# A change to a kernel

A Trainium2 kernel in raw Bass. Each change is traced through the code before it is run; then its result is given, and at the end why.

## The inputs

From the reference program:

~~~python
D_MODEL = 1024
BATCH = 1
SEQ = 256
DEPTH = 2
N_MEM = 256
BRANCH_WIDTH = 512
N_BRANCH = 3
MLA_HEADS = 8
MLA_NOPE = 64
MLA_ROPE = 32
MLA_QK = MLA_NOPE + MLA_ROPE
MLA_V = BRANCH_WIDTH // MLA_HEADS
Q_RANK = 384
KV_RANK = 256
ROPE_THETA = 10000.0
Q_BLOCK = 128
SG_CHUNK = 128
SG_GROUPS = 4
SG_WIDTH = BRANCH_WIDTH
X_HEADS = 4
X_HEAD_DIM = BRANCH_WIDTH // X_HEADS
D_FF = 2688
N_EXPERTS = 8
TOP_K = 2
D_FF_EXPERT = 3584
N_DENSE = (DEPTH + 1) // 2
N_MOE = DEPTH // 2
EPS = 1e-6
P_DQ = Q_RANK
P_DKV = KV_RANK
P_KR = MLA_ROPE
P_SG = 2 * SG_WIDTH
P_XQ = X_HEADS * X_HEAD_DIM
P_GATE = N_BRANCH * D_MODEL
P_TOTAL = P_DQ + P_DKV + P_KR + P_SG + P_XQ + P_GATE
SPLITS = [P_DQ, P_DQ + P_DKV, P_DQ + P_DKV + P_KR, P_DQ + P_DKV + P_KR + P_SG,
          P_DQ + P_DKV + P_KR + P_SG + P_XQ]
kernel_name = 'hybrid_mla_sgmlp_mem_moe_encoder'
~~~

The reference program's inputs, by name, type and shape:

~~~text
x: float32 [1, 256, 1024]
mem: float32 [1, 256, 1024]
positions: int32 [1, 256]
g_mix: float32 [2, 1024]
w_in: float32 [2, 1024, 5280]
g_q: float32 [2, 384]
g_kv: float32 [2, 256]
w_uq: float32 [2, 384, 768]
w_uk: float32 [2, 256, 512]
w_uv: float32 [2, 256, 512]
g_sg: float32 [2, 512]
w_s: float32 [2, 4, 128, 128]
b_s: float32 [2, 4, 128]
g_mem: float32 [1024]
w_mkv: float32 [2, 1024, 1024]
w_br: float32 [2, 3, 512, 1024]
b_gate: float32 [2, 3, 1024]
w_out: float32 [2, 1024, 1024]
g_ffn: float32 [2, 1024]
dense_w1: float32 [1, 1024, 2688]
dense_w3: float32 [1, 1024, 2688]
dense_w2: float32 [1, 2688, 1024]
w_router: float32 [1, 1024, 8]
moe_w1: float32 [1, 8, 1024, 3584]
moe_w3: float32 [1, 8, 1024, 3584]
moe_w2: float32 [1, 8, 3584, 1024]
g_final: float32 [1024]
~~~

## The kernel

This version passes the check below. Parts that the changes do not touch are left out, as marked.

~~~python
from contextlib import ExitStack
import numpy as np
import concourse.bass as bass
from concourse import mybir
F32 = mybir.dt.float32
F32R = mybir.dt.float32r
I32 = mybir.dt.int32
U32 = mybir.dt.uint32
ALU = mybir.AluOpType
ACT = mybir.ActivationFunctionType
AX_X = mybir.AxisListType.X
P = 128
CAP = 128
# ... lines 14 to 19 left out
HALF = 512
# ... lines 21 to 23 left out
    def __init__(self, bank, use, per=0):
        self.bank, self.use, self.per = bank, use, per
def plan_psum(depth, heads, x_heads, fcd, nblk):
    groups, used, turn = {}, [0] * 8, [0]
    def take(name, bank=None, among=(0, 1, 2, 3, 6, 7)):
        if bank is None:
            bank = among[turn[0] % len(among)]
            turn[0] += 1
        used[bank] += 1
        groups[name] = Group(bank, used[bank])
# ... lines 34 to 36 left out
    for l in range(depth):
# ... lines 38 to 71 left out
        if l % 2 == 0:
            for c in range(fcd):
                for n in range(4 if c == MEM_AT else 0):
                    take(("nT", 3 * l + 3, n), among=(0, 1, 2, 3))
                take(("up", l, c), among=(0, 1, 2, 3))
            for n in range(4):
                take(("y", l, n), bank=4 + n)
            turn[0] = 0
        else:
# ... lines 81 to 88 stand in the diff
                inside.append(("e1", b, 2 * (b % 2)))
# ... lines 90 to 99 stand in the diff
            for name, n, bank in inside:
                groups[name, n].per = used[bank] - start[bank]
    return groups
def mixer_steps(heads, x_heads):
    steps = []
    fill = [(n, d) for n in (1, 2) for d in range(8)]
    for i in range(x_heads + 2):
        if i < x_heads:
            steps.append(("ms", i))
# ... lines 109 to 115 left out
    for kind in ("qT", "kT"):
# ... lines 117 to 127 left out
def build(nc, x, mem, positions, g_mix, w_in, g_q, g_kv, w_uq, w_uk, w_uv, g_sg, w_s, b_s, g_mem,
          w_mkv, w_br, b_gate, w_out, g_ffn, dense_w1, dense_w3, dense_w2, w_router, moe_w1, moe_w3,
          moe_w2, g_final, out):
    DEPTH, D, PT = w_in.shape
    SEQ = x.shape[1]
    QR, KVR = g_q.shape[1], g_kv.shape[1]
    SG = g_sg.shape[1]
    G = w_s.shape[1]
    NBR, BW = w_br.shape[1], w_br.shape[2]
    NOPE, ROPE, H, XH = 64, 32, 8, 4
    QK = NOPE + ROPE
    FD, FE, NE = dense_w1.shape[2], moe_w1.shape[3], moe_w1.shape[1]
    T, KD = SEQ // P, D // P
    KB = BW // P
    FCD, FCM = FD // P, FE // P
    BD, BM = 2, 4
    ND, NM = -(-FCD // BD), FCM // BM
# ... lines 145 to 149 left out
    JOBS = NE * (-(-SEQ // CAP))
# ... lines 151 to 153 left out
    with ExitStack() as ctx:
        def sb(name, shape, dt=F32):
            return ctx.enter_context(nc.sbuf_tensor(name, shape, dt))
        def sem(name):
            return ctx.enter_context(nc.semaphore(name))
# ... lines 159 to 164 left out
        x_sb = sb("x_sb", [P, T, D])
        hn = sb("hn", [P, T, D])
        hT = [sb(f"hT_{i}", [P, KD, SEQ], F32R) for i in ("hi", "lo")]
        mT = [sb(f"mT_{i}", [P, KD, SEQ], F32R) for i in ("hi", "lo")]
        yT = [sb(f"yT_{i}", [P, 2, KB, SEQ], F32R) for i in ("hi", "lo")]
        cqkv = sb("cqkv", [P, T, QR + KVR + ROPE])
        cT = sb("cT", [P, 5, SEQ])
        sgv = sb("sgv", [P, T * SG])
        qxT = sb("qxT", [P, XH, SEQ])
        mkT = sb("mkT", [P, XH, SEQ])
        mv = sb("mv", [P, T, BW])
        pbuf = sb("pbuf", [P, T * D])
# ... lines 177 to 183 stand in the diff
        half_gate = sb("half_gate", [P, DEPTH * NBR * KD])
        inv_freq = sb("inv_freq", [P, ROPE // 2])
        pos_i = sb("pos_i", [P, T], I32)
# ... lines 187 to 198 left out
        wrt = sb("wrt", [P, KD, NE])
        logits = sb("logits", [P, T, NE])
        top_v = sb("top_v", [P, T, 8])
        top_i = sb("top_i", [P, T, 8], U32)
        top_f = sb("top_f", [P, T, 8])
# ... lines 204 to 212 stand in the diff
        q_sb = scratch[:, 0:T * H * QK].rearrange("p (t h d) -> p t h d", t=T, h=H)
        k_sb = scratch[:, 1536:1536 + T * H * QK].rearrange("p (t h d) -> p t h d", t=T, h=H)
        v_sb = scratch[:, 3072:3072 + T * BW].rearrange("p (t c) -> p t c", t=T)
        qT = scratch[:, 4096:4096 + H * SEQ].rearrange("p (h s) -> p h s", h=H)
        kT = scratch[:, 6144:6144 + H * SEQ].rearrange("p (h s) -> p h s", h=H)
        prob = pbuf[:, 0:2 * T * SEQ].rearrange("p (n t s) -> p n t s", n=2, t=T)
        probT = pbuf[:, 2 * T * SEQ:].rearrange("p (n t s) -> p n t s", n=2, t=T)
        junk, pT_flat = pbuf[:, 0:2 * HALF], pbuf[:, 2 * HALF:]
        uT = junk.rearrange("p (g s) -> p g s", g=G)
# ... lines 222 to 232 left out
        gated_tmp = sgv[:, 0:2 * SEQ].rearrange("p (n s) -> p n s", n=2)
        vec_rows = sgv[0:n_vec, 0:P]
        gain_rows = cqkv[0:KD, 0, 0:P]
        silu_d = junk.rearrange("p (n s) -> p n s", n=4)
        g32_d = pT_flat[:, 0:2 * SEQ].rearrange("p (n s) -> p n s", n=2)
        gated_d = [v[:, :, 0:BD, :] for v in yT]
        silu_m = junk.rearrange("p (n s) -> p n s", n=2)
# ... lines 240 to 253 stand in the diff
                        ("kv", DEPTH * 2), ("sg", DEPTH * G), ("gate", DEPTH * NBR * KD)):
            c_of[name] = at
# ... lines 256 to 271 left out
        consts = sem("consts")
# ... lines 273 to 275 left out
        squares = sem("squares")
        hn_ready = sem("hn_ready")
# ... lines 278 to 289 left out
        silu_ready = sem("silu_ready")
        gap_ready = sem("gap_ready")
# ... lines 292 to 305 stand in the diff
            return w[r0:r1, c0:c1].rearrange("(k p) c -> p k c", p=P)
        pieces, nth_piece = [], {}
        turn = 0
        def piece(key, slots, *parts, split=True, slot=None):
# ... lines 310 to 314 left out
            nth_piece[key] = len(pieces)
# ... lines 316 to 356 left out
        def e_source(kind, b, half, e, shift=0):
            if kind == "w2":
                r0 = (b * BM + half * BM // 2) * P
                src = moe_w2[0, shift:, :, :][e, r0:r0 + BM // 2 * P, :]
            else:
                w = moe_w1 if kind == "w1" else moe_w3
                src = w[0, shift:, :, :][e, half * D // 2:(half + 1) * D // 2, b * BM * P:(b + 1) * BM * P]
# ... lines 364 to 370 left out
        PER_E = len(e_pieces)
# ... lines 372 to 385 left out
        def full(eng, name, j=0):
            reached(eng, name, j)
            return banks[groups[name].bank]
        def read(eng, name, j=0):
            g = groups[name]
            eng.wait_ge(bank_free[g.bank], g.use + g.per * j)
        def free(ins, name):
            ins.then_inc(bank_free[groups[name].bank], 1)
# ... lines 394 to 401 left out
        def room(name, after=0):
            limit = marks[name][0] + after
            for m, n in enumerate(split_order):
                key, slot = pieces[n][:2]
# ... lines 406 to 416 left out
        def job_room(name, after=0):
            limit = marks[name][0] + after
            return sum(1 for i in range(PER_E + EARLY)
                       if i < SPLIT or marks[("e_piece",) + e_pieces[i - SPLIT]][0] < limit)
        block = ctx.enter_context(nc.Block())
        @block.gpsimd
        def _(pool):
            nc.gpsimd.memset(ident[:, :], 0.0).then_inc(pool_step, 1)
            pool.wait_ge(pool_step, 1)
            nc.gpsimd.affine_select(out=ident[:, :], in_=ident[:, :], compare_op=ALU.not_equal, fill=1.0,
                                    base=0, pattern=[[-1, P]], channel_multiplier=1).then_inc(consts, 1)
# ... lines 428 to 432 left out
                           b_gate.rearrange("l n (k p) -> (l n k) p", p=P)).then_inc(vecs_in, 16)
            pool.dma_start(pos_i[:, :], positions[0].rearrange("(t p) -> p t", p=P),
                           allow_slow_non_contiguous=True).then_inc(pos_in, 16)
# ... lines 436 to 454 stand in the diff
            def mark(ins, *names):
                nonlocal count
                count += 1
                ins.then_inc(products, 1)
                if recording:
                    for name in names:
                        marks[name] = [count, 0]
            def claim(name, j=0):
                g = groups[name]
                if g.use > 1:
                    pe.wait_ge(bank_free[g.bank], g.use - 1 + g.per * j)
                return banks[g.bank]
# ... lines 467 to 488 left out
            def tok(t):
                return slice(t * P, (t + 1) * P)
            pe.wait_ge(consts, 1)
# ... lines 492 to 501 left out
            def transpose_norm(i):
                for t in range(T):
                    pe.wait_ge(hn_ready, T * i + t + 1)
# ... lines 505 to 512 left out
            for l in range(DEPTH):
                def token_major(name, src, norm=None):
                    bs = None
                    for k in range(2):
                        w = weight((name, l, k), KD // 2)
                        width = w[0].shape[2]
# ... lines 519 to 604 left out
                for step in steps:
# ... lines 606 to 646 left out
                    elif kind in ("qT", "kT"):
# ... lines 648 to 653 left out
                        src = q_sb if kind == "qT" else k_sb
# ... lines 655 to 703 left out
                if l % 2 == 0:
                    def up(b_):
                        w1 = weight(("w1", l, b_), KD)
                        last = min(BD, FCD - b_ * BD) - 1
                        for cc in range(last + 1):
# ... lines 709 to 714 left out
                            w3 = weight(("w3", l, b_), KD)
# ... lines 716 to 747 left out
            b = claim(("logits", l))
            for t in range(T):
                ins = nc.tensor.transpose(b[:, t * NE:(t + 1) * NE], logT[:, tok(t)], ident[0:NE, 0:NE])
            mark(ins, ("logits", l))
            pe.wait_ge(consts, N_CONST)
            pe.wait_ge(mask_ready, 1)
            b = claim(("rank", l))
            nc.tensor.matmul(b[:, 0:NE], lower[:, :], mask[:, 0, :], start=True, stop=True)
            nc.tensor.matmul(b[:, NE:2 * NE], ones[:, :], mask[:, 0, :], start=True, stop=False)
            nc.tensor.matmul(b[:, NE:2 * NE], lower[:, :], mask[:, 1, :], start=False, stop=True)
# ... lines 758 to 775 stand in the diff
                    pe.wait_ge(lo_ready, E0 + i + 1 + PER_E * j)
                    return [w[:, (E0 + i) % SPLIT, :].rearrange("p (k c) -> p k c", k=2 if kind == "w2" else 4)
                            for w in (whi, wlo)]
                def up(kind, name, b_):
                    b = claim((name, b_), j)
# ... lines 781 to 787 stand in the diff
                def hidden_T(b_):
                    read(pe, ("e3", b_), j)
                    b = claim(("eT", b_), j)
                    for c in range(BM):
                        ins = nc.tensor.transpose(b[:, tok(c)], g32_m[:, b_ % 2, tok(c)], ident[:, :])
                    mark(ins, ("eT", b_))
                def down(b_):
                    read(pe, ("eT", b_), j)
                    for half in range(2):
                        w = e_weight("w2", b_, half)
                        for n in range(2):
                            if b_ == 0 and half == 0:
                                claim(("ey", n), j)
                            last = b_ == NM - 1 and half == 1
                            ins = acc3(banks[4 + n][:, :], lambda a, c: gated_m[a][:, b_ % 2, tok(2 * half + c)],
                                       lambda a, c: w[a][:, c, n * HALF:(n + 1) * HALF], range(2),
                                       b_ == 0 and half == 0, last)
                            if last and n == 0:
                                mark(ins, ("ey", 0))
                        mark(ins, ("e_piece", "w2", b_, half), *([("ey", 1)] if last else []))
                for b_ in range(NM):
                    up("w1", "e1", b_)
# ... lines 810 to 836 stand in the diff
            recording = False
            for name in set(marks) - names:
                marks[name][1] = count - before
            pe.wait_ge(flag_ready, 1)
            overflow = pe.value_load(more[0:1, 0:1], min_val=0, max_val=1)
            with pe.If(overflow > 0):
                with pe.Fori(NE, JOBS) as j:
                    job(j)
# ... lines 845 to 850 stand in the diff
                    if old[3] is None:
                        reached(sp, old[0])
                    else:
                        sp.wait_ge(lo_ready, old[3] + 1)
                if scratch is not None:
                    read(sp, ("o", scratch, T - 1))
            for t in range(T):
                sp.dma_start(hn[:, t, :], mem[0, t * P:(t + 1) * P, :]).then_inc(mem_in[t], 16)
            for n, (key, slot, parts, n_split) in enumerate(pieces):
                if n == MIX_RAW:
                    sp.dma_start(x_sb[:, :, :], x[0].rearrange("(t p) c -> p t c", p=P)).then_inc(x_in, 16)
                wait_slot(slot, key[1] if slot >= MIX_RAW and n_split is not None else None)
                offset = 0
                for src in parts:
                    chunks, width = src.shape[1], src.shape[2]
                    dst = raw[:, slot, offset:offset + chunks * width].rearrange("p (k c) -> p k c", k=chunks)
# ... lines 867 to 872 stand in the diff
                    sp.wait_ge(lo_ready, E0 + i - RAW + 1 + PER_E * j)
                    if i < PER_E:
                        src = e_source(*e_pieces[i], e)
                    else:
                        src = e_source(*e_pieces[i - PER_E], 0 if last else e, 0 if last else 1)
                    dst = raw[:, slot, :].rearrange("p (k c) -> p k c", k=src.shape[1])
                    sp.dma_start(dst, src).then_inc(raw_in[slot], 16)
            with sp.Fori(0, NE - 1) as e:
# ... lines 881 to 883 left out
            sp.dma_start(gf_row, g_final.partition_broadcast(P)).then_inc(gf_in, 16)
            sp.wait_ge(flag_ready, 1)
            overflow = sp.value_load(more[0:1, 0:1], min_val=0, max_val=1)
# ... lines 887 to 890 left out
            for t in range(T):
                sp.wait_ge(y_final, t + 1)
                sp.dma_start(out[0, t * P:(t + 1) * P, :], hn[:, t, :]).then_inc(stored, 16)
            sp.wait_ge(stored, 16 * T)
        @block.scalar
        def _(act):
# ... lines 897 to 899 left out
            def hi_parts(m_end):
                nonlocal n_hi
                for m in range(n_hi, m_end):
                    n = split_order[m]
                    raw_wait(act, n)
                    if m >= SPLIT:
                        reached(act, ("piece",) + pieces[split_order[m - SPLIT]][0])
                    nc.scalar.activation(whi[:, m % SPLIT, 0:floats(n)], raw[:, pieces[n][1], 0:floats(n)],
                                         ACT.Copy).then_inc(hi_ready, 1)
                n_hi = max(n_hi, m_end)
            def own_squares():
                if n_sq:
                    act.wait_ge(squares, n_sq)
            def square(src, width, col):
                nonlocal n_sq
                own_squares()
                nc.scalar.activation(junk[:, 0:width], src, ACT.Square,
                                     accum_out=sumsq[:, col:col + 1]).then_inc(squares, 1)
                n_sq += 1
            def half_square(t, n):
                square(x_sb[:, t, n * HALF:(n + 1) * HALF], HALF, 6 + 2 * t + n)
            def norm_hi(i, dst, gain):
                for n in range(4):
                    b = full(act, ("nT", i, n))
                    for c in range(2):
                        k = 2 * n + c
                        ins = nc.scalar.activation(dst[0][:, k, :], b[:, c * SEQ:(c + 1) * SEQ], ACT.Copy,
# ... lines 927 to 929 left out
            for l in range(DEPTH):
# ... lines 931 to 1006 left out
                for step in steps:
# ... lines 1008 to 1033 left out
                    elif kind == "mo":
                        b = full(act, name)
                        nc.scalar.activation(yT[0][:, 1, step[1], :], b[:, 0:SEQ], ACT.Copy).then_inc(y_hi, 1)
# ... lines 1037 to 1043 left out
                for n in range(2):
                    b = full(act, ("oT", l, n))
                    nc.scalar.activation(yT[0][:, 0, 2 * n:2 * n + 2, :].rearrange("p h s -> p (h s)"), b[:, :],
                                         ACT.Copy).then_inc(y_hi, 1)
# ... lines 1048 to 1059 left out
                if l == DEPTH - 1:
                    act.wait_ge(router_in, 16)
                    nc.scalar.activation(router[0][:, :, 0:NE], wrt[:, :, :], ACT.Copy).then_inc(router_hi, 1)
# ... lines 1063 to 1065 left out
                if l % 2 == 0:
                    for t in range(T):
                        act.dma_start(hn[:, t, :], mem[0, t * P:(t + 1) * P, :]).then_inc(mem_in[t], 16)
                    for c in range(FCD):
                        if c == MEM_AT:
                            hi_parts(room(("up", l, c - 1), 1))
                            norm_hi(3 * l + 3, mT, c_of["mem"])
                        hi_parts(room(("up", l, c)))
# ... lines 1074 to 1081 stand in the diff
            def rows_T(name, n, j):
                b = full(act, name, j)
                for c in range(4):
# ... lines 1085 to 1092 stand in the diff
                    nonlocal n_hi
                    for i in range(n_hi, i_end):
                        act.wait_ge(raw_in[i % RAW], 16 * (PER_E // RAW) * j + (e_base[i % RAW] + 16 * (i // RAW + 1)))
                        reached(act, ("e_piece",) + e_pieces[i - SPLIT], j if i >= SPLIT else j - 1)
                        nc.scalar.activation(whi[:, (E0 + i) % SPLIT, :], raw[:, i % RAW, :],
                                             ACT.Copy).then_inc(hi_ready, 1)
                    n_hi = max(n_hi, i_end)
                def hidden_hi(b_):
                    hi_parts(job_room(("eT", b_)))
                    b = full(act, ("eT", b_), j)
                    nc.scalar.activation(gated_m[0][:, b_ % 2, :], b[:, :], ACT.Copy).then_inc(g_hi, 1)
                for b_ in range(NM):
                    hi_parts(job_room(("e1", b_)))
                    b = full(act, ("e1", b_), j)
                    if b_ >= 2:
                        read(act, ("e3", b_ - 2), j)
                    else:
                        read(act, ("e3", NM - 1 - b_), j - 1)
# ... lines 1111 to 1128 stand in the diff
            act.wait_ge(flag_ready, 1)
            overflow = act.value_load(more[0:1, 0:1], min_val=0, max_val=1)
# ... lines 1131 to 1139 stand in the diff
            def link(ins):
                nonlocal n_step
                n_step += 1
                ins.then_inc(dve_step, 1)
                dve.wait_ge(dve_step, n_step)
            V = nc.vector
            def inv_sqrt(a, z):
                v, w, y = nr[:, 0, a:z], nr[:, 1, a:z], rin[:, a:z]
                link(V.tensor_scalar(y.bitcast(I32), v.bitcast(I32), -0.5, 1597463007.0, ALU.mult, ALU.add))
# ... lines 1149 to 1161 left out
            def lo_parts(m_end):
                nonlocal n_lo
                for m in range(n_lo, m_end):
                    n = split_order[m]
                    size = floats(n)
                    dve.wait_ge(hi_ready, m + 1)
                    V.tensor_tensor(wlo[:, m % SPLIT, 0:size], raw[:, pieces[n][1], 0:size],
                                    whi[:, m % SPLIT, 0:size].bitcast(F32), ALU.subtract).then_inc(lo_ready, 1)
                n_lo = max(n_lo, m_end)
            def normalise(i):
                row_scales(i)
                for t in range(T):
                    V.tensor_scalar(hn[:, t, :], x_sb[:, t, :], rin[:, 6 + t:7 + t], None,
                                    ALU.mult).then_inc(hn_ready, 1)
            def normalise_memory(loads):
                for t in range(T):
                    dve.wait_ge(mem_in[t], 16 * loads)
                    V.tensor_scalar(hn[:, t, :], hn[:, t, :], rin[:, 8 + t:9 + t], None, ALU.mult).then_inc(hn_ready, 1)
# ... lines 1180 to 1223 left out
            for l in range(DEPTH):
                if l:
                    lo_parts(room(("y", l - 1, 0)))
                    for n in range(2):
                        for t in range(T):
                            b = full(dve, ("y", l - 1, 2 * t + n))
                            xs = x_sb[:, t, n * HALF:(n + 1) * HALF]
# ... lines 1231 to 1261 left out
                for t in range(T):
                    V.tensor_scalar(sv[:, t, :], sv[:, t, :], rin[:, 4 + t:5 + t], None,
                                    ALU.mult).then_inc(vn_ready, 1)
# ... lines 1265 to 1295 left out
                V.tensor_tensor(yT[1][:, 0, :, :], uT, yT[0][:, 0, :, :].bitcast(F32), ALU.subtract).then_inc(yb_ready, 1)
# ... lines 1297 to 1309 left out
                def unit_merge(n, d):
# ... lines 1311 to 1323 left out
                    if n == 0:
                        link(V.tensor_copy(mT[0][:, d, :], mixT[:, d, :]))
                        V.tensor_tensor(mT[1][:, d, :], mixT[:, d, :], mT[0][:, d, :].bitcast(F32),
                                        ALU.subtract).then_inc(merged, 1)
                for step in steps:
# ... lines 1329 to 1332 left out
                    if kind in ("ms", "as"):
# ... lines 1334 to 1338 left out
                        V.tensor_scalar(nmax[:, nth % 2, :], rmax[:, nth % 2, :], -(XS if kind == "ms" else QS), None,
                                        ALU.mult).then_inc(max_ready, 1)
# ... lines 1341 to 1386 left out
                for n in range(2):
                    b = full(dve, ("oT", l, n))
                    dve.wait_ge(y_hi, l * (XH + 2) + XH + n + 1)
                    part = [v[:, 0, 2 * n:2 * n + 2, :].rearrange("p h s -> p (h s)") for v in yT]
# ... lines 1391 to 1394 left out
                for n in range(2):
                    for t in range(T):
# ... lines 1397 to 1399 left out
                        xs = x_sb[:, t, n * HALF:(n + 1) * HALF]
# ... lines 1401 to 1405 left out
                if l == DEPTH - 1:
                    dve.wait_ge(router_hi, 1)
                    V.tensor_tensor(router[1][:, :, 0:NE], wrt[:, :, :], router[0][:, :, 0:NE].bitcast(F32),
                                    ALU.subtract).then_inc(router_lo, 1)
# ... lines 1410 to 1412 left out
                if l % 2 == 0:
                    for c in range(FCD):
                        if c == MEM_AT - 2:
                            normalise_memory(2)
                        if c == MEM_AT:
                            lo_parts(room(("up", l, c - 1), 1))
                            norm_lo(3 * l + 3, mT, c_of["mem"])
                        lo_parts(room(("up", l, c)))
                        dve.wait_ge(silu_ready, c + 1)
                        b = banks[groups["up", l, c].bank]
                        g = g32_d[:, c % 2, :]
                        part = [v[:, c // BD % 2, c % BD, :] for v in gated_d]
# ... lines 1425 to 1434 stand in the diff
            b = full(dve, ("logits", l))
            free(V.tensor_copy(logits[:, :, :].rearrange("p t e -> p (t e)"), b[:, 0:T * NE]), ("logits", l))
            read(dve, ("logits", l))
            for t in range(T):
                link(V.max(top_v[:, t, :], logits[:, t, :]))
                link(V.max_index(top_i[:, t, :], top_v[:, t, :], logits[:, t, :]))
            link(V.tensor_copy(top_f[:, :, :], top_i[:, :, :]))
            V.tensor_tensor(gap[:, 0, :], top_v[:, :, 1], top_v[:, :, 0], ALU.subtract).then_inc(gap_ready, 1)
            dve.wait_ge(consts, N_CONST)
            for n in range(2):
                for t in range(T):
                    ins = V.tensor_scalar(hot[:, n, t, :], iota_e[:, :], top_f[:, t, n:n + 1], None, ALU.is_equal)
            link(ins)
            V.tensor_tensor(mask[:, :, :], hot[:, 0, :, :], hot[:, 1, :, :], ALU.add).then_inc(mask_ready, 1)
            dve.wait_ge(mask_ready, 1)
            dve.wait_ge(gap_exp, 1)
# ... lines 1451 to 1477 stand in the diff
                dve.wait_ge(rows_hi, nth)
                for c in range(4):
                    part = [v[:, n, c * CAP:(c + 1) * CAP] for v in hselT]
                    ins = V.scalar_tensor_tensor(out=part[1], in0=b[:, c * CAP:(c + 1) * CAP],
# ... lines 1482 to 1492 stand in the diff
                    nonlocal n_lo
                    for i in range(n_lo, i_end):
                        s = (E0 + i) % SPLIT
                        dve.wait_ge(hi_ready, PER_E * j + (E0 + i + 1))
                        V.tensor_tensor(wlo[:, s, :], raw[:, i % RAW, :], whi[:, s, :].bitcast(F32),
                                        ALU.subtract).then_inc(lo_ready, 1)
                    n_lo = max(n_lo, i_end)
                def hidden_lo(b_):
                    lo_parts(job_room(("eT", b_)))
                    b = full(dve, ("eT", b_), j)
                    dve.wait_ge(g_hi, NM * j + (b_ + 1))
                    free(V.tensor_tensor(gated_m[1][:, b_ % 2, :], b[:, :], gated_m[0][:, b_ % 2, :].bitcast(F32),
                                         ALU.subtract), ("eT", b_))
                for b_ in range(NM):
                    lo_parts(job_room(("e1", b_)))
                    if b_:
                        hidden_lo(b_ - 1)
                    lo_parts(job_room(("e3", b_)))
# ... lines 1511 to 1541 stand in the diff
            dve.wait_ge(flag_ready, 1)
            overflow = dve.value_load(more[0:1, 0:1], min_val=0, max_val=1)
# ... lines 1544 to 1549 stand in the diff
                V.scalar_tensor_tensor(out=hn[:, t, :], in0=x_sb[:, t, :], scalar=rin[:, 6 + t:7 + t], in1=gf_row,
                                       op0=ALU.mult, op1=ALU.mult).then_inc(y_final, 1)
# ... lines 1552 to 1554 left out
def kernel(**inputs):
# ... lines 1556 to 1559 left out
    for name in _INS:
        a = np.ascontiguousarray(inputs[name])
        arrays[f"in_{name}"] = a
        args.append(nc.dram_tensor(f"in_{name}", a.shape, mybir.dt.from_np(a.dtype), kind="ExternalInput").ap())
    args.append(nc.dram_tensor("out", inputs["x"].shape, F32, kind="ExternalOutput").ap())
    build(nc, *args)
    return run_bass_kernel_spmd(nc, [arrays], core_ids=[0]).results[0]["out"]
~~~

## The check

Each version is built for the chip and then run in the instruction-level simulator with its race detector on. The run must end, and the outputs must be finite and agree with the reference within bounds. A version can fail by a data race, a semaphore race, a deadlock, NaN or inf, wrong values, a read of memory that it has not written, or a refusal by the build. The simulator fills memory that was never written with NaN and refuses most reads of bytes that still belong to an earlier tile.

## Change 1, to the kernel above

~~~diff
--- before.py
+++ after.py
@@ -81,8 +81,8 @@
             take(("logT", l), bank=6)
             take(("logits", l), bank=7)
             take(("rank", l), bank=6)
-            take(("gather0", l, 0), bank=7)
-            take(("gather0", l, 1), bank=6)
+            take(("rows0", l, 0), bank=7)
+            take(("rows0", l, 1), bank=6)
             start = list(used)
             inside = []
             for b in range(nblk):
@@ -90,10 +90,7 @@
                 if b:
                     inside.append(("eT", b - 1, 2 * ((b - 1) % 2)))
                 inside.append(("e3", b, 2 * (b % 2) + 1))
-                if b == 0:
-                    inside.append(("selT", 0, 3))
-            inside += [("gather", 0, 7), ("eT", nblk - 1, 0), ("gather", 1, 6), ("ey", 0, 4), ("ey", 1, 5)]
-            inside += [("scatter", n, n) for n in range(4)]
+            inside += [("rows", 0, 7), ("eT", nblk - 1, 0), ("rows", 1, 6), ("ey", 0, 4), ("ey", 1, 5)]
             for name, n, bank in inside:
                 used[bank] += 1
                 groups[name, n] = Group(bank, used[bank])
@@ -177,7 +174,6 @@
         ident = sb("ident", [P, P])
         lower = sb("lower", [P, P])
         ones = sb("ones", [P, P])
-        iota_cap = sb("iota_cap", [P, CAP])
         iota_e = sb("iota_e", [P, NE])
         n_vec = 2 * DEPTH * KD + DEPTH * (3 + 2 + G) + DEPTH * NBR * KD
         cols = sb("cols", [P, n_vec + KD])
@@ -204,9 +200,10 @@
         gap = sb("gap", [P, 4, T])
         hot = sb("hot", [P, 2, T, NE])
         mask = sb("mask", [P, T, NE])
-        comb = sb("comb", [P, T, JOBS + 8])
-        rank = sb("rank", [P, T, JOBS + 8])
-        cur = sb("cur", [P, 2, T])
+        zeros = sb("zeros", [P, SEQ])
+        place = sb("place", [P, T, NE])
+        slot_f = sb("slot_f", [P, 2, T])
+        slot_i = sb("slot_i", [P, 2, T], I32)
         most = sb("most", [P, 2])
         more = sb("more", [P, 1], I32)
         scratch = raw[:, MIX_RAW:, :].rearrange("p n c -> p (n c)")
@@ -240,14 +237,14 @@
         g32_m = pT_flat.rearrange("p (n s) -> p n s", n=2)
         gated_m = [v[:, :, 0:2, :].rearrange("p n a s -> p n (a s)") for v in yT]
         hselT = [v[:, :, 2:4, :].rearrange("p n a s -> p n (a s)") for v in yT]
-        hT_flat = [v[:, :, :].rearrange("p k s -> p (k s)") for v in hT]
-        y_part = [v[:, 0:D] for v in hT_flat]
-        sel = hT_flat[0][:, D:D + T * CAP].rearrange("p (t s) -> p t s", t=T)
-        selT = hT_flat[0][:, D + T * CAP:D + 2 * T * CAP].rearrange("p (t s) -> p t s", t=T)
+        row_in_slot = cqkv[:, :, :].rearrange("p t c -> p (t c)")[:, 0:D]
+        y_slot = sgv[:, :]
+        picked = [hn, pbuf[:, :].rearrange("p (t c) -> p t c", t=T)]
+        rows_by_slot = nc.dram_tensor("rows_by_slot", [JOBS + 1, CAP, D], F32, kind="Internal").ap()
+        y_by_slot = nc.dram_tensor("y_by_slot", [JOBS, CAP, D], F32, kind="Internal").ap()
         router = [v[:, :, :, :].rearrange("p n k s -> p (n k s)")[:, 0:KD * P].rearrange("p (k e) -> p k e", k=KD)
                   for v in yT]
         logT = qxT[0:NE, 0, :]
-        hn_part = [v[:, :, :].rearrange("p k s -> p (k s)").rearrange("p (t c) -> p t c", t=T) for v in mT]
         gf_row = mkT[:, :, :].rearrange("p k s -> p (k s)")
         at, c_of = 0, {}
         for name, n in (("mix", DEPTH * KD), ("ffn", DEPTH * KD), ("q", DEPTH * 3),
@@ -292,14 +289,16 @@
         gap_exp = sem("gap_exp")
         mask_ready = sem("mask_ready")
         flag_ready = sem("flag_ready")
-        ey_hi = sem("ey_hi")
+        zeroed = sem("zeroed")
+        slots_known = sem("slots_known")
+        dispatched = sem("dispatched")
+        slots_moved = sem("slots_moved")
+        all_stored = sem("all_stored")
+        picked_in = [sem(f"picked_in{t}") for t in range(T)]
+        x_final = sem("x_final")
         router_hi = sem("router_hi")
         router_lo = sem("router_lo")
-        hn_hi = sem("hn_hi")
-        hn_lo = sem("hn_lo")
         y_hi = sem("y_hi")
-        cur_ready = sem("cur_ready")
-        sel_ready = sem("sel_ready")
         y_final = sem("y_final")
         def rows(w, c0, c1, r0=0, r1=None):
             r1 = w.shape[0] if r1 is None else r1
@@ -436,19 +435,31 @@
             pool.dma_start(wrt[:, :, :], w_router[0].rearrange("(k p) e -> p k e", p=P)).then_inc(router_in, 16)
             for tile in (lower, ones):
                 nc.gpsimd.memset(tile[:, :], 1.0).then_inc(pool_step, 1)
+            nc.gpsimd.memset(zeros[:, :], 0.0).then_inc(consts, 1)
             for i in range(ROPE // 2):
                 f = np.float32(1.0) / np.power(np.float32(10000.0), np.float32(2 * i) / np.float32(ROPE))
                 nc.gpsimd.memset(inv_freq[:, i:i + 1], float(f)).then_inc(pool_step, 1)
             pool.wait_ge(pool_step, 3)
             nc.gpsimd.affine_select(out=lower[:, :], in_=lower[:, :], compare_op=ALU.is_gt, fill=0.0,
                                     base=0, pattern=[[1, P]], channel_multiplier=-1).then_inc(consts, 1)
-            nc.gpsimd.iota(iota_cap[:, :], pattern=[[1, CAP]], base=0, channel_multiplier=0,
-                           allow_small_or_imprecise_dtypes=True).then_inc(consts, 1)
             nc.gpsimd.iota(iota_e[:, :], pattern=[[1, NE]], base=0, channel_multiplier=0,
                            allow_small_or_imprecise_dtypes=True).then_inc(consts, 1)
-            nc.gpsimd.memset(rank[:, :, :], -1.0).then_inc(consts, 1)
-            nc.gpsimd.memset(comb[:, :, :], 0.0).then_inc(consts, 1)
-        N_CONST = 6
+            pool.wait_ge(slots_known, 1)
+            pool.wait_ge(zeroed, 16 * (JOBS + 1 + JOBS - NE))
+            for t in range(T):
+                pool.wait_ge(hn_ready, T * (3 * DEPTH - 1) + t + 1)
+                for n in range(2):
+                    nc.gpsimd.indirect_dma_start(
+                        out=rows_by_slot.rearrange("j s d -> (j s) d"),
+                        out_offset=bass.IndirectOffsetOnAxis(ap=slot_i[:, n, t:t + 1], axis=0),
+                        in_=hn[:, t, :], in_offset=None).then_inc(dispatched, 16)
+            pool.wait_ge(all_stored, 1)
+            for t in range(T):
+                for n in range(2):
+                    nc.gpsimd.indirect_dma_start(
+                        out=picked[t][:, n, :], out_offset=None, in_=y_by_slot.rearrange("j s d -> (j s) d"),
+                        in_offset=bass.IndirectOffsetOnAxis(ap=slot_i[:, n, t:t + 1], axis=0)).then_inc(picked_in[t], 16)
+        N_CONST = 4
         @block.tensor
         def _(pe):
             count, recording = 0, True
@@ -758,18 +769,14 @@
             nc.tensor.matmul(b[:, 2 * NE:3 * NE], ones[:, :], mask[:, 0, :], start=True, stop=False)
             ins = nc.tensor.matmul(b[:, 2 * NE:3 * NE], ones[:, :], mask[:, 1, :], start=False, stop=True)
             mark(ins, ("rank", l))
-            def gather(name, n, j):
+            def slot_rows_T(name, n, j):
                 b = claim(name, j)
                 for c in range(4):
-                    for t in range(T):
-                        for a in range(2):
-                            ins = nc.tensor.matmul(b[:, c * CAP:(c + 1) * CAP], hn_part[a][:, t, tok(4 * n + c)],
-                                                   sel[:, t, :], start=(t + a == 0), stop=(t + a == T))
+                    ins = nc.tensor.transpose(b[:, c * CAP:(c + 1) * CAP], row_in_slot[:, tok(4 * n + c)], ident[:, :])
                 mark(ins, name)
-            pe.wait_ge(hn_lo, T)
-            pe.wait_ge(sel_ready, 1)
+            pe.wait_ge(slots_moved, 16)
             for n in range(2):
-                gather(("gather0", l, n), n, 0)
+                slot_rows_T(("rows0", l, n), n, 0)
             def job(j):
                 def e_weight(kind, b_, half):
                     i = e_at[kind, b_, half]
@@ -781,7 +788,7 @@
                     for half in range(2):
                         w = e_weight(kind, b_, half)
                         if name == "e1" and b_ == 0:
-                            read(pe, ("gather", half), j - 1)
+                            read(pe, ("rows", half), j - 1)
                         ins = acc3(b[:, :], lambda a, k: hselT[a][:, half, tok(k)], lambda a, k: w[a][:, k, :],
                                    range(4), half == 0, half == 1)
                         mark(ins, ("e_piece", kind, b_, half), *([(name, b_)] if half else []))
@@ -810,27 +817,13 @@
                     if b_:
                         hidden_T(b_ - 1)
                     up("w3", "e3", b_)
-                    if b_ == 0:
-                        b = claim(("selT", 0), j)
-                        for t in range(T):
-                            ins = nc.tensor.transpose(b[:, tok(t)], sel[:, t, :].bitcast(F32), ident[:, :])
-                        mark(ins, ("selT", 0))
                     if b_:
                         down(b_ - 1)
-                pe.wait_ge(sel_ready, j + 2)
-                gather(("gather", 0), 0, j)
+                pe.wait_ge(slots_moved, 32 * j + 32)
+                slot_rows_T(("rows", 0), 0, j)
                 hidden_T(NM - 1)
-                gather(("gather", 1), 1, j)
+                slot_rows_T(("rows", 1), 1, j)
                 down(NM - 1)
-                read(pe, ("selT", 0), j)
-                for n in range(2):
-                    read(pe, ("ey", n), j)
-                    for t in range(T):
-                        b = claim(("scatter", 2 * n + t), j)
-                        for a in range(2):
-                            ins = nc.tensor.matmul(b[:, :], selT[:, t, :], y_part[a][:, n * HALF:(n + 1) * HALF],
-                                                   start=(a == 0), stop=(a == 1))
-                        mark(ins, ("scatter", 2 * n + t))
             before, names = count, set(marks)
             with pe.Fori(0, NE) as j:
                 job(j)
@@ -845,6 +838,9 @@
         @block.sync
         def _(sp):
             last_in = {}
+            empties = [rows_by_slot[i] for i in range(JOBS + 1)] + [y_by_slot[i] for i in range(NE, JOBS)]
+            to_zero = {(w, 0, b): empties[4 * b + 2 * i:4 * b + 2 * i + 2] for i, w in enumerate(("w1", "w3"))
+                       for b in range(ND)}
             def wait_slot(slot, scratch):
                 if slot in last_in:
                     old = pieces[last_in[slot]]
@@ -867,6 +863,10 @@
                     sp.dma_start(dst, src).then_inc(raw_in[slot], 16)
                     offset += chunks * width
                 last_in[slot] = n
+                for empty in to_zero.pop(key, []):
+                    sp.wait_ge(consts, N_CONST)
+                    sp.dma_start(empty.rearrange("s (r c) -> s r c", c=SEQ),
+                                 zeros[:, :].unsqueeze(1).broadcast_to([P, D // SEQ, SEQ])).then_inc(zeroed, 16)
             def job_loads(j, e, last):
                 for i in range(EARLY, PER_E + EARLY):
                     slot = i % RAW
@@ -1074,8 +1074,6 @@
                         b = full(act, ("up", l, c))
                         nc.scalar.activation(silu_d[:, c % 4, :], b[:, 0:SEQ], ACT.Silu).then_inc(silu_ready, 1)
                     hi_parts(room(("y", l, 0)))
-            for t in range(T):
-                nc.scalar.activation(hn_part[0][:, t, :], hn[:, t, :], ACT.Copy).then_inc(hn_hi, 1)
             act.wait_ge(gap_ready, 1)
             nc.scalar.activation(gap[:, 1, :], gap[:, 0, :], ACT.Exp).then_inc(gap_exp, 1)
             gain = c_of["ffn"] + (DEPTH - 1) * KD
@@ -1085,8 +1083,10 @@
                     ins = nc.scalar.activation(hselT[0][:, n, c * CAP:(c + 1) * CAP], b[:, c * CAP:(c + 1) * CAP],
                                                ACT.Copy, scale=cols[:, gain + 4 * n + c:gain + 4 * n + c + 1])
                 ins.then_inc(rows_hi, 1)
+            act.wait_ge(dispatched, 16 * 2 * T)
+            act.dma_start(row_in_slot, rows_by_slot[0]).then_inc(slots_moved, 16)
             for n in range(2):
-                rows_T(("gather0", DEPTH - 1, n), n, 0)
+                rows_T(("rows0", DEPTH - 1, n), n, 0)
             def expert(j):
                 n_hi = EARLY
                 def hi_parts(i_end):
@@ -1111,18 +1111,19 @@
                     free(nc.scalar.activation(silu_m[:, b_ % 2, :], b[:, :], ACT.Silu), ("e1", b_))
                     if b_:
                         hidden_hi(b_ - 1)
-                    else:
-                        hi_parts(job_room(("selT", 0)))
-                        b = full(act, ("selT", 0), j)
-                        free(nc.scalar.activation(selT.rearrange("p t s -> p (t s)"), b[:, 0:T * P],
-                                                  ACT.Copy), ("selT", 0))
+                    if b_ == 1:
+                        act.dma_start(row_in_slot, rows_by_slot[1:][j]).then_inc(slots_moved, 16)
                 hidden_hi(NM - 1)
                 for n in range(2):
-                    rows_T(("gather", n), n, j)
+                    rows_T(("rows", n), n, j)
                 hi_parts(job_room(("ey", 0)))
-                for n in range(2):
-                    b = full(act, ("ey", n), j)
-                    nc.scalar.activation(y_part[0][:, n * HALF:(n + 1) * HALF], b[:, :], ACT.Copy).then_inc(ey_hi, 1)
+                act.wait_ge(slots_moved, 32 * j + 32)
+                b = full(act, ("ey", 0), j)
+                ins = nc.scalar.activation(y_slot[:, 0:HALF], b[:, :], ACT.Copy)
+                free(ins, ("ey", 0))
+                for n in range(2):
+                    read(act, ("ey", n), j)
+                act.dma_start(y_by_slot[j], y_slot).then_inc(slots_moved, 16)
                 hi_parts(PER_E + EARLY)
             with act.Fori(0, NE) as j:
                 expert(j)
@@ -1131,9 +1132,13 @@
             with act.If(overflow > 0):
                 with act.Fori(NE, JOBS) as j:
                     expert(j)
-            for n in range(4):
-                read(act, ("scatter", n), overflow * (JOBS - NE) + (NE - 1))
-                half_square(n % 2, n // 2)
+                act.wait_ge(slots_moved, 16 * (2 * JOBS + 1))
+            act.wait_ge(slots_moved, 16 * (2 * NE + 1))
+            act.sem_inc(all_stored, 1)
+            for t in range(T):
+                act.wait_ge(x_final, t + 1)
+                for n in range(2):
+                    half_square(t, n)
         @block.vector
         def _(dve):
             n_step = 0
@@ -1425,10 +1430,6 @@
                         link(V.tensor_tensor(g, silu_d[:, c % 4, :], b[:, SEQ:2 * SEQ], ALU.mult))
                         link(V.tensor_copy(part[0], g))
                         free(V.tensor_tensor(part[1], g, part[0].bitcast(F32), ALU.subtract), ("up", l, c))
-            for t in range(T):
-                dve.wait_ge(hn_hi, t + 1)
-                V.tensor_tensor(hn_part[1][:, t, :], hn[:, t, :], hn_part[0][:, t, :].bitcast(F32),
-                                ALU.subtract).then_inc(hn_lo, 1)
             l = DEPTH - 1
             b = full(dve, ("logT", l))
             free(V.tensor_copy(logT, b[0:NE, 0:SEQ]), ("logT", l))
@@ -1451,27 +1452,22 @@
             link(V.tensor_scalar(gap[:, 2, :], gap[:, 1, :], 1.0, None, ALU.add))
             link(V.reciprocal(gap[:, 3, :], gap[:, 2, :]))
             link(V.tensor_tensor(gap[:, 2, :], gap[:, 1, :], gap[:, 3, :], ALU.mult))
-            for t in range(T):
-                link(V.tensor_scalar(comb[:, t, 0:NE], hot[:, 0, t, :], gap[:, 3, t:t + 1], None, ALU.mult))
-                link(V.scalar_tensor_tensor(out=comb[:, t, 0:NE], in0=hot[:, 1, t, :], scalar=gap[:, 2, t:t + 1],
-                                            in1=comb[:, t, 0:NE], op0=ALU.mult, op1=ALU.add))
-            for p in range(1, JOBS // NE):
-                ins = V.tensor_copy(comb[:, :, p * NE:(p + 1) * NE], comb[:, :, 0:NE])
-            link(ins)
             b = full(dve, ("rank", l))
             rk = logits[:, :, :]
             link(V.scalar_tensor_tensor(out=rk, in0=b[:, 0:T * NE].rearrange("p (t e) -> p t e", t=T), scalar=1.0,
                                         in1=mask[:, :, :], op0=ALU.add, op1=ALU.mult))
             free(V.tensor_reduce(most[:, 0:1], b[:, 2 * NE:3 * NE], AX_X, ALU.max), ("rank", l))
-            for p in range(JOBS // NE):
-                ins = V.tensor_scalar(rank[:, :, p * NE:(p + 1) * NE], rk, -1.0 - p * CAP, None, ALU.add)
-            link(ins)
+            over = place[:, :, :]
+            link(V.tensor_scalar(over, rk, float(CAP), float((NE - 1) * CAP), ALU.is_gt, ALU.mult))
+            link(V.scalar_tensor_tensor(out=over, in0=rk, scalar=-1.0, in1=over, op0=ALU.add, op1=ALU.add))
+            link(V.scalar_tensor_tensor(out=over, in0=iota_e[:, :].unsqueeze(1).broadcast_to([P, T, NE]),
+                                        scalar=float(CAP), in1=over, op0=ALU.mult, op1=ALU.add))
+            for n in range(2):
+                link(V.tensor_tensor(hot[:, n, :, :], hot[:, n, :, :], over, ALU.mult))
+            link(V.tensor_reduce(slot_f[:, :, :], hot[:, :, :, :], AX_X, ALU.add))
+            V.tensor_copy(slot_i[:, :, :], slot_f[:, :, :]).then_inc(slots_known, 1)
             read(dve, ("rank", l))
             V.tensor_scalar(more[:, :], most[:, 0:1], float(CAP), None, ALU.is_gt).then_inc(flag_ready, 1)
-            def select(j):
-                for t in range(T):
-                    ins = V.tensor_scalar(sel[:, t, :], iota_cap[:, :], cur[:, 0, t:t + 1], None, ALU.is_equal)
-                ins.then_inc(sel_ready, 1)
             gain = c_of["ffn"] + (DEPTH - 1) * KD
             def rows_T(name, n, j, nth):
                 b = full(dve, name, j)
@@ -1482,11 +1478,8 @@
                                                  scalar=cols[:, gain + 4 * n + c:gain + 4 * n + c + 1],
                                                  in1=part[0].bitcast(F32), op0=ALU.mult, op1=ALU.subtract)
                 free(ins, name)
-            V.tensor_copy(cur[:, 0, :], rank[:, :, 0]).then_inc(cur_ready, 1)
-            dve.wait_ge(cur_ready, 1)
-            select(0)
             for n in range(2):
-                rows_T(("gather0", l, n), n, 0, n + 1)
+                rows_T(("rows0", l, n), n, 0, n + 1)
             def expert(j):
                 n_lo = EARLY
                 def lo_parts(i_end):
@@ -1511,31 +1504,13 @@
                     b = full(dve, ("e3", b_), j)
                     read(dve, ("e1", b_), j)
                     free(V.tensor_tensor(g32_m[:, b_ % 2, :], silu_m[:, b_ % 2, :], b[:, :], ALU.mult), ("e3", b_))
-                    if b_ == 1:
-                        full(dve, ("selT", 0), j)
-                        V.tensor_copy(cur[:, 0, :], rank[:, :, bass.ds(j + 1, 1)].rearrange("p t o -> p (t o)")).then_inc(cur_ready, 1)
-                        V.tensor_copy(cur[:, 1, :], comb[:, :, bass.ds(j, 1)].rearrange("p t o -> p (t o)")).then_inc(cur_ready, 1)
-                        dve.wait_ge(cur_ready, 2 * j + 3)
-                        select(j + 1)
                 hidden_lo(NM - 1)
                 for n in range(2):
-                    rows_T(("gather", n), n, j, 2 * j + (n + 3))
-                lo_parts(job_room(("gather", 1)))
-                for n in range(2):
-                    b = full(dve, ("ey", n), j)
-                    dve.wait_ge(ey_hi, 2 * j + (n + 1))
-                    part = [v[:, n * HALF:(n + 1) * HALF] for v in y_part]
-                    free(V.tensor_tensor(part[1], b[:, :], part[0].bitcast(F32), ALU.subtract), ("ey", n))
-                for n in range(2):
-                    for t in range(T):
-                        if n + t == 1:
-                            lo_parts(job_room(("scatter", 0)))
-                        name = ("scatter", 2 * n + t)
-                        read(dve, name, j - 1)
-                        b = full(dve, name, j)
-                        xs = x_sb[:, t, n * HALF:(n + 1) * HALF]
-                        free(V.scalar_tensor_tensor(out=xs, in0=b[:, :], scalar=cur[:, 1, t:t + 1], in1=xs,
-                                                    op0=ALU.mult, op1=ALU.add), name)
+                    rows_T(("rows", n), n, j, 2 * j + (n + 3))
+                lo_parts(job_room(("rows", 1)))
+                dve.wait_ge(slots_moved, 32 * j + 32)
+                b = full(dve, ("ey", 1), j)
+                free(V.tensor_copy(y_slot[:, HALF:], b[:, :]), ("ey", 1))
                 lo_parts(PER_E + EARLY)
             with dve.Fori(0, NE) as j:
                 expert(j)
@@ -1544,6 +1519,15 @@
             with dve.If(overflow > 0):
                 with dve.Fori(NE, JOBS) as j:
                     expert(j)
+            for t in range(T):
+                dve.wait_ge(picked_in[t], 32)
+                for n in range(2):
+                    ins = V.scalar_tensor_tensor(out=x_sb[:, t, :], in0=picked[t][:, n, :],
+                                                 scalar=gap[:, 3 - n, t:t + 1], in1=x_sb[:, t, :],
+                                                 op0=ALU.mult, op1=ALU.add)
+                    if n == 0:
+                        link(ins)
+                ins.then_inc(x_final, 1)
             dve.wait_ge(gf_in, 16)
             row_scales(-1)
             for t in range(T):
~~~

### Trace

1. Hunks in diff order.
   - Plan: `gather0`/`gather` become `rows0`/`rows` on banks 7 and 6; `selT` (bank 3) and `scatter` (banks 0-3) go.
   - Buffers: `iota_cap`, `comb`, `rank`, `cur` go; `zeros`, `place`, `slot_f`, `slot_i` come. `row_in_slot` lies in `cqkv`, `y_slot` is `sgv`, `picked` is `[hn, pbuf]`, and two DRAM tensors appear.
   - Semaphores: `zeroed`, `slots_known`, `dispatched`, `slots_moved`, `all_stored`, `picked_in[t]`, `x_final`.
   - Pool: `zeros` memset, `N_CONST = 4`, indirect scatter, indirect gather.
   - PE: selection matmuls become transposes of `row_in_slot`; scatter goes.
   - SP: zero fills tied to the `w1`/`w3` pieces of layer 0.
   - ACT: slot loads and stores, half of the `ey` evacuation, final squares per `t`.
   - DVE: slot arithmetic, the other half of `ey`, weighted combine.

2. Bank counts. NM = 28/4 = 7. Bank 0 takes e1 0,2,4,6 and eT 0,2,4,6, so per = 8; bank 2 takes 6; bank 1 takes 4; bank 3 takes 3; banks 4 to 7 take one each. `read(pe, ("rows", half), j - 1)` at j=0 waits for use-1, which is the `rows0` use of the same bank. `read(act, ("e3", NM - 1 - b_), j - 1)` names e3 6 (last on bank 1) and e3 5 (last on bank 3), the last users of `silu_m` slots 0 and 1. The counts agree.

3. Constants. Increments of `consts`: ident, zeros, lower, iota_e, hence 4. `pool_step` still reaches 3 through the ident memset and the two tile memsets ahead of `lower`'s select. Closed.

4. Zero fill. JOBS = 8·2 = 16, so `empties` has 17 + 8 = 25 entries. ND = 11 gives slices 4b+2i up to 43; b=6, i=0 takes [24:26], one entry. All 25 are issued, and the pool waits for 16·25 = 400. The destination is [128, 4, 256] and so is the broadcast source. `y_by_slot[0..7]` is not zeroed, but jobs 0 to 7 store to it. Every row is written before a read.

5. Slot arithmetic. `rk` is the one-based rank. Rank 1 of expert e gives e·128. Rank 129 gives 128 + 7·128 + 128e = (8+e)·128, the first row of overflow job 8+e. Unselected experts are multiplied by `hot` = 0. The reduce maps [P,2,T,NE] to [P,2,T], exact in fp32, and each chained operation has `link`. Weights: n=0 takes `gap[:, 3]` = 1/(1+e) and n=1 takes `gap[:, 2]`. Values are right.

6. Dispatch. The pool waits for `hn_ready` 11 and 12 (T·5+t+1), the sixth normalisation, together with `slots_known` and `zeroed`. ACT waits for `dispatched` ≥ 64, all four DMAs in full, before loading row block 0. Each (token, expert) pair has its own row, so no index repeats within a DMA. Closed by the 64.

7. Does `slots_moved` let a wait pass on the wrong increment? The first load gives 16. In job 0, the load at `b_ == 1` gives 32, and PE, ACT and DVE wait for 32·0+32 = 32. Its store then gives 48. Job 3: store 2 ends at 112, the load makes 128 = 32·3+32. Job 7 waits for 256 and its store makes 272 = 16·17. The next DMA is issued only after ACT itself saw the full value, so each wait demands everything issued so far. The Trainium skill's page on DMA warns that two DMAs sharing a semaphore may fill each other's count; here the threshold is the whole sum of both, which closes it.

8. Reuse of the staging buffers. The load in job j overwrites `row_in_slot` after ACT passed `full` for the previous rows transposes. `y_slot[:, 0:HALF]` (ACT) and `y_slot[:, HALF:]` (DVE) are written after the 32j+32 wait, so store j-1 has landed. The store is issued after `read(act, ("ey", n), j)` for both n, one bank freed by ACT and one by DVE. Sound.

9. Does removing `hi_parts(job_room(("selT", 0)))` block the flow? ACT next runs `hi_parts(job_room(("e1", 1)))`, whose limit lies later in PE's order and so covers the w3 parts of e3 0. DVE keeps `lo_parts(job_room(("e3", b_)))`, and ACT converts before its slot wait. No cycle shows.

10. Gather back. `all_stored` rises after `slots_moved` 272 (528 with overflow), when PE, ACT and DVE are past `silu_m` and `g32_m`. So the gathers may overwrite `pbuf` and `hn`. DVE waits for `picked_in[t]` ≥ 32, both DMAs for that t.

11. What else touches `pbuf` at the tail? `picked[1]` is `pbuf[:, :].rearrange("p (t c) -> p t c", t=T)`: columns 0 to 2047, with `picked[1][:, 0, :]` on columns 0 to 1023. ACT's tail is:
   `act.wait_ge(x_final, t + 1)` then `half_square(t, n)`.
   That reaches `square`, whose output is `junk[:, 0:width]`, width 512, and `junk` is `pbuf[:, 0:2 * HALF]`. So each final square writes `pbuf` columns 0 to 511.

12. First trip by hand. The pool issues gathers (0,0), (0,1), (1,0), (1,1). `picked_in[0]` reaches 32, DVE combines t=0, and `x_final` becomes 1. ACT passes `x_final` ≥ 1 and writes `pbuf` 0 to 511. Meanwhile gather (1,0) writes `pbuf` 0 to 1023 for token tile 1, with completion only on `picked_in[1]`, which ACT never waits for. DVE, once `picked_in[1]` reaches 32, reads `picked[1][:, 0, :]` from the same columns.

13. Does any wait order ACT's t=0 squares against that gather or read? `own_squares` waits only for ACT's earlier squares. `x_final` 1 comes from the t=0 combine, which precedes DVE's t=1 read and says nothing about gather (1,0). DVE's waits before t=1 are `picked_in[1]` and its own `dve_step`, neither raised by ACT. The first DVE wait on squares could only be in `row_scales(-1)`, after both combines. Nothing closes it. For t=1 the squares wait for `x_final` 2, after the reads, so only t=0's are exposed.

14. The former tail had no such overlap: `scatter` results came from PSUM, and `pbuf` held no live data when squares wrote `junk`. Here ACT's scratch output lands in token tile 1's expert rows. Depending on timing, values could also be wrong, but the unordered write/write and write/read pairs exist on every schedule.

15. Forecast: plan, counts, slot arithmetic and job handshakes hold. The one fault is the t=0 `half_square` writing `junk` over `picked[1]` with no ordering against gather (1,0) or DVE's t=1 read. A race detector should report that before any output comparison.

Verdict before the run: it fails with a data race (chance of passing: 4 in 100).

### Result

The version failed with a data race.

~~~text
RaceCondition: Single-core race (core 0)
WRITE(pbuf) without proper synchronization with prior op WRITE(pbuf) that updates picked_in1 to 16, but this WRITE only waited on picked_in1 >= 0. The prior op is SDMA packets on SWDGE queue 0 (qPoolDynamic) engines 0,1,2,3,4,5,6,7,8,9,10,11,12,13,14,15 (#14 on engine 0).
Prior Instruction I-112 :  PL DMACopy out=[dt.float32@pbuf_set:[[2048, 128], [1, 1024]]] in=[dt.float32@y_by_slot_set:[[1024, 2048], [1, 1024]], dt.int32@slot_i_set+1:[[4, 128], [1, 1]], R[Pool_last_index_110]] queue=qPoolDynamic mode=Copy oob_is_err=True cce_op=AluOpType.bypass single_packet=False ant_dge_precooked=False  update:S[picked_in1]+=16
Current Instruction I-9722 : ACT Activation wait:S[squares]>=30 out=[dt.float32@pbuf_set:[[2048, 128], [1, 512]], dt.float32@sumsq_set+6:[[12, 128], [1, 1]]] in=[dt.float32@x_sb_set:[[2048, 128], [1, 512]], 0, 1, 0] func=ActivationFunctionType.Square  update:S[squares]++1
~~~

## Trying a fix

Steps 11 to 13 found it. I-112, reading `slot_i_set+1` and raising `picked_in1` to 16, is gather (1,0); I-9722, writing `sumsq_set+6`, is the first t=0 square. The repair must hold every square until both combines are done, which `x_final` at T proves.

~~~diff
--- before.py
+++ after.py
@@ -1137,5 +1137,5 @@
             act.sem_inc(all_stored, 1)
             for t in range(T):
-                act.wait_ge(x_final, t + 1)
+                act.wait_ge(x_final, T)
                 for n in range(2):
                     half_square(t, n)
~~~

`x_final` reaches 2 only after DVE has waited for `picked_in[1]` at 32 and finished reading `picked[1]`, so both the gathers and the reads precede every write of `junk`. DVE waits for no square between its two combines, so no cycle arises, and no count changes. The remaining risk is a second fault hidden behind this one, in the left-out `row_scales` or in the comparison of outputs; the handshakes before the tail appear closed. Chance of passing: 88 in 100.

The patched version passed the check.

The run confirms that waiting for `x_final` at T removes the race and that the outputs agree; the patched version was not run on a chip. The patch cures the fault and gives up the overlap of the t=0 squares with the t=1 gathers and combine.

"must hold every square" is too strong: the t=1 squares already waited, and the t=0 squares could write to a buffer with no live data. "every write of `junk`" is true only of the tail.

## Why change 1 failed

The rule that unordered accesses to the same bytes are a hazard comes from the message and from the Trainium skill's architecture page, by which engines are ordered only through semaphores.

A chip can be harmed: squares landing after the gather and before DVE's read would replace expert values. Not run there.

The trace in hindsight. The forecast was right. Steps 11 to 13 decided it, and step 12 named the exact pair in the message.

Step 7 is false in "The next DMA is issued only after ACT itself saw the full value". The load of job j+1 goes out at `b_ == 1` with no ACT wait for store j's 32j+48, so both can be in flight. The threshold 32(j+1)+32, the sum of all increments issued by then, closes that place.

The patched version passes, so the check finds no fault in the places of steps 7 to 10. Step 13 leans on the left-out `row_scales` only for where DVE first waits on `squares`; the race does not depend on it.

To carry over. When a change gathers live data into a buffer whose alias serves as a throwaway output elsewhere, list every writer of that alias and check that each is ordered against the gathers into the bytes it writes and against the reads of those bytes, whatever their loop index. With fp32 data, as here, a writer of other bytes, or one ordered before the gathers, needs no such wait.
